# A change to a kernel

A Trainium2 kernel in Tile for eight cores. Each change is traced through the code before it is run; then its result is given, and at the end why.

## The inputs

From the reference program:

~~~python
D_MODEL = 1024
BATCH = 1
SEQ = 2048
DEPTH = 1
ATT_HEADS = 8
ATT_KV_HEADS = 2
HEAD_DIM = 64
ATT_WIDTH = ATT_HEADS * HEAD_DIM
KV_WIDTH = ATT_KV_HEADS * HEAD_DIM
IDX_HEADS = 8
IDX_DIM = 64
TOPK_MAX = 256
Q_BLOCK = 128
ROPE_THETA = 500000.0
ROPE_FRACTION = 4
HG_HEADS = 4
HG_KDIM = 128
HG_VDIM = 128
HG_FWIDTH = HG_HEADS * HG_KDIM
HG_WIDTH = HG_HEADS * HG_VDIM
CHUNK = 64
MIX_WIDTH = ATT_WIDTH + HG_WIDTH
D_FF = ((-(-8 * D_MODEL // 3) + 255) // 256) * 256
NORM_EPS = 1e-6
IN_SPLITS = (ATT_WIDTH, KV_WIDTH, KV_WIDTH, IDX_HEADS * IDX_DIM, IDX_DIM, IDX_HEADS,
             HG_FWIDTH, HG_FWIDTH, HG_WIDTH, HG_WIDTH)
IN_WIDTH = sum(IN_SPLITS)
kernel_name = "hymba_dsa_hgrn2_sandwich_layer"
_drawn_inputs = setup_float32
def setup_float32(seed: int = 0) -> dict:
    key = jax.random.key(0)
    ks = jax.random.split(key, 13)
    f32 = jnp.float32
    def w(k, shape, fan_in):
        return jax.random.normal(k, shape, f32) * (fan_in ** -0.5)
    def gain(k, shape):
        return 1.0 + 0.02 * jax.random.normal(k, shape, f32)
    return {
        "x": jax.random.normal(ks[0], (BATCH, SEQ, D_MODEL), f32),
        "norm_pre_mix": gain(ks[1], (DEPTH, D_MODEL)),
        "w_in": w(ks[2], (DEPTH, D_MODEL, IN_WIDTH), D_MODEL),
        "w_out": w(ks[3], (DEPTH, MIX_WIDTH, D_MODEL), MIX_WIDTH),
        "norm_post_mix": gain(ks[4], (DEPTH, D_MODEL)),
        "hg_lower_bound": jax.random.normal(ks[5], (DEPTH + 1, HG_FWIDTH), f32),
        "hg_out_norm": gain(ks[6], (DEPTH, HG_WIDTH)),
        "norm_pre_ffn": gain(ks[7], (DEPTH, D_MODEL)),
        "w_gate": w(ks[8], (DEPTH, D_MODEL, D_FF), D_MODEL),
        "w_up": w(ks[9], (DEPTH, D_MODEL, D_FF), D_MODEL),
        "w_down": w(ks[10], (DEPTH, D_FF, D_MODEL), D_FF),
        "norm_post_ffn": gain(ks[11], (DEPTH, D_MODEL)),
    }
def setup_float32(seed=0):
    import zlib
    import numpy as np
    out = dict(_drawn_inputs(seed))
    spreads = {}
    factors = {'norm_post_mix': 3.496,
     'hg_out_norm': 3.459,
     'norm_pre_ffn': 3.443,
     'norm_post_ffn': 4.894}
    for name, (base, spread) in spreads.items():
        noise = np.random.default_rng([zlib.crc32(name.encode()), seed]).standard_normal(out[name].shape)
        drawn = base * np.exp(spread * noise) if base else spread * noise
        out[name] = __import__('jax').numpy.asarray(drawn.astype(out[name].dtype))
    for name, factor in factors.items():
        out[name] = (out[name] * factor).astype(out[name].dtype)
    return out
def setup_inputs():
    return {k: jnp.asarray(v).astype(jnp.bfloat16) for k, v in setup_float32(0).items()}
~~~

## The kernel

This version passes the check below. Parts that the changes do not touch are left out, as marked.

~~~python
from statistics import NormalDist
import numpy as np
import ml_dtypes
import concourse.bass as bass
from concourse import mybir
FP = mybir.dt.float32
BF = mybir.dt.bfloat16
AF = mybir.ActivationFunctionType
OP = mybir.AluOpType
MYB = mybir.EngineType
ENG4 = (MYB.DVE, MYB.Activation, MYB.PE, MYB.Pool, MYB.SP)
NB, J, R = 16, 16, 8
D, DFF, NF = 1024, 2816, 22
EPS = 1e-6
SAFE = 600.0
NITER = 7
OV = (12.0, 4.0)
NR = 6
CQ, CK, CV, CQI, CKI, CWI, CHQ, CHF, CHI, CHG = 0, 512, 640, 768, 1280, 1344, 1352, 1864, 2376, 2888
def input_shard_spec():
    return {}
def _tables():
# ... lines 23 to 41 left out
        for T in range(2):
# ... lines 43 to 73 left out
def kernel(tc, ins, outs):
    nc = tc.nc
    V, A, PE, G, SY = nc.vector, nc.scalar, nc.tensor, nc.gpsimd, nc.sync
# ... lines 77 to 84 left out
    t_cm = nc.inline_tensor(np.tile(cmask_np, (4, 1)).astype(np.int32), name="tabcm")
# ... lines 86 to 98 left out
    ps = es.enter_context(tc.tile_pool(name="ps", bufs=1, space=bass.MemoryType.PSUM))
    P0 = es.enter_context(tc.tile_pool(name="p0", bufs=1))
    def b1(shape=(128, 512), dt=FP):
        return ps.tile(list(shape), dt, name="b1", tag="b1", bufs=4)
    def b2(shape=(128, 2, 512), dt=FP):
        return ps.tile(list(shape), dt, name="b2", tag="b2", bufs=2)
    xt = P0.tile([128, 2, D], BF, name="xt")
    xv = x[:, :, :].rearrange("o (b r j) d -> (o r) b j d", r=R, j=J)[bass.ds(pidA, 1)]
    for T in range(2):
        A.dma_start(out=xt[:, T, :],
                    in_=xv[:, T * 8:(T + 1) * 8].rearrange("o b j d -> (o b) j d"))
    cb = P0.tile([128, 3, 128], BF, name="cb")
    SY.dma_start(out=cb[:], in_=t_cb[:, :, :])
    ident, rot, ones = cb[:, 0, :], cb[:, 1, :], cb[:, 2, :]
    def wslice(w, a, b):
        return lambda t: SY.dma_start(out=t[:].rearrange("p (k c) -> p k c", k=8)[:, :, 0:b - a], in_=w[:, :, a:b])
    def ld_kv(t):
        v = t[:].rearrange("p (k c) -> p k c", k=8)
        SY.dma_start(out=v[:, :, 0:256], in_=w_in[:, :, CK:CQI])
        SY.dma_start(out=v[:, :, 256:328], in_=w_in[:, :, CKI:CHQ])
    def ld_wo(a):
        return lambda t: SY.dma_start(out=t[:].rearrange("p (k c) -> p k c", k=4),
                                      in_=w_out[a:a + 512].rearrange("(h p) d -> p h d", p=128))
    def ld_gu(f):
        def go(t):
            v = t[:].rearrange("p (a k c) -> p a k c", a=2, k=8)
            SY.dma_start(out=v[:, 0], in_=w_gate[:, :, f * 128:f * 128 + 256])
            SY.dma_start(out=v[:, 1], in_=w_up[:, :, f * 128:f * 128 + 256])
        return go
    def ld_dn(f):
        m = min(4, NF - f)
        return lambda t: SY.dma_start(out=t[:].rearrange("p (f c) -> p f c", f=4)[:, 0:m, :], in_=w_down[:, f:f + m, :])
# ... lines 131 to 141 left out
    Pr = es.enter_context(tc.tile_pool(name="wr", bufs=1))
    def fetch(upto):
        while len(ring) <= min(upto, len(plan) - 1):
            nm, fn = plan[len(ring)]
            t = Pr.tile([128, 4096], BF, name="wr_" + nm, tag="wr", bufs=NR)
            if nm in gates:
                A.copy(out=t[0:1, 0:1], in_=gates[nm])
            fn(t)
            ring.append(t)
    def W(nm, oldest=None):
        i = pidx_of[nm]
        base = pidx_of[oldest] if oldest else i
        fetch(max(i, min(base + NR - 1, cap[0])))
        return ring[i]
    gpre = P0.tile([128, 2, 8], BF, name="gpre")
    hgn = P0.tile([128, 4, 128], BF, name="hgn")
    hlb = P0.tile([128, 2, 4], BF, name="hlb")
    with nc.allow_non_contiguous_dma("gains by partition"):
        A.dma_start(out=gpre[:, 0, :], in_=ins["norm_pre_mix"][0].rearrange("(k p) -> p k", p=128))
    small = P0.tile([128, 32], FP, name="small")
    SY.dma_start(out=small[:], in_=t_small[bass.ds(pidS, 1)].rearrange("o p k -> (o p) k"))
    fetch(0)
    cs = P0.tile([128, 2, 256], FP, name="cs")
    SY.dma_start(out=cs[:], in_=t_cs[bass.ds(pidS, 1)].rearrange("o p c k -> (o p) c k"))
    fetch(2)
    selm = P0.tile([128, 128], BF, name="selm")
# ... lines 168 to 172 left out
    cm = P0.tile([128, 32], mybir.dt.int32, name="cm")
    SY.dma_start(out=cm[:], in_=t_cm[:, :])
    rst = P0.tile([128, 1024], BF, name="rst")
    SY.dma_start(out=rst[:], in_=t_rst[:, :])
    nhalf = P0.tile([128, 8], FP, name="nhalf")
    G.memset(nhalf[:], -0.5)
    phalf = P0.tile([128, 1], FP, name="phalf")
    G.memset(phalf[:], 0.5)
    def rstd_of(ssq, n, eps, width, nm):
        m = P0.tile([128, width], FP, name=nm + "_m")
        V.tensor_scalar(out=m[:], in0=ssq, scalar1=1.0 / n, scalar2=eps, op0=OP.mult, op1=OP.add)
        rs = P0.tile([128, width], FP, name=nm + "_r")
        G.tensor_tensor(out=rs[:], in0=m[:], in1=nhalf[:, 0:width], op=OP.pow)
        return rs
    gat = P0.tile([128, R, 514], BF, name="gat")
    gki = P0.tile([128, R, 256], BF, name="gki")
    qT = P0.tile([128, 2, 4, 256], BF, name="qT")
    G.memset(qT[64:128, 0], 0.0)
    G.memset(qT[0:64, 1], 0.0)
    qiT = P0.tile([128, 4, 256], BF, name="qiT")
    wi = P0.tile([128, 2, 8], FP, name="wi")
    gg = P0.tile([128, 4, 256], BF, name="gg")
    recv = P0.tile([128, R, 768], BF, name="recv")
    ro = [P0.tile([128, R, 128], BF, name=f"ro{T}") for T in range(2)]
    gatI, gatK = gki[:], gat[:]
    CC = tc.collective(replica_groups=groups, shared_outs=[gat[:], gki[:], recv[:], ro[0][:], ro[1][:]], sems=5)
    cc = CC.__enter__()
    attT = P0.tile([128, 4, 256], BF, name="attT")
    hgT = P0.tile([128, 4, 256], BF, name="hgT")
    lbs = P0.tile([128, 4], FP, name="lbs")
    Pidx = tc.tile_pool(name="pidx", bufs=1, reuse_waits="tile")
    pidx = Pidx.__enter__()
    S = [pidx.tile([128, 1024 * (T + 1)], FP, name=f"S{T}") for T in range(2)]
    mq = [pidx.tile([128, 1024 * (T + 1)], BF, name=f"mq{T}") for T in range(2)]
    Kt = pidx.tile([128, NB, 128], BF, name="Kt")
    Vt = pidx.tile([128, NB, 128], BF, name="Vt", tag="selT", bufs=1)
    vblks = [pidx.tile([128, 8, 4, 64], BF, name=f"vblk{i}") for i in range(2)]
    for i in range(2):
        G.memset(vblks[i][:], 0.0)
    Pl = tc.tile_pool(name="pl", bufs=1, reuse_waits="tile")
    pl = Pl.__enter__()
    h2T = pl.tile([128, 8, 256], BF, name="h2T")
    gB = pl.tile([128, 2, D], BF, name="gB")
    SY.dma_start(out=gB[:, 0, :], in_=ins["norm_post_mix"][0:1, :].partition_broadcast(128).rearrange("p o d -> p (o d)"))
    SY.dma_start(out=gB[:, 1, :], in_=ins["norm_post_ffn"][0:1, :].partition_broadcast(128).rearrange("p o d -> p (o d)"))
    Pin = tc.tile_pool(name="pin", bufs=1, reuse_waits="tile")
    pin = Pin.__enter__()
    def wv(nm, oldest=None):
        return W(nm, oldest)[:].rearrange("p (k c) -> p k c", k=8)
    hT = pin.tile([128, 8, 256], BF, name="hT")
    ssq = P0.tile([128, 8], FP, name="ssq")
    def norm_stat(src, ssq_col, nm):
        junk = pin_junk(nm)
        A.activation(out=junk[:], in_=src, func=AF.Square, accum_out=ssq[:, ssq_col:ssq_col + 1])
        return rstd_of(ssq[:, ssq_col:ssq_col + 1], D, EPS, 1, nm)
    def norm_a(src, rs, nm):
        hh = pin_junk(nm + "h")
        V.tensor_scalar(out=hh[:], in0=src, scalar1=rs[:, 0:1], scalar2=None, op0=OP.mult)
        pt = b1((128, 8, 128), BF)
        for k in range(8):
            PE.transpose(pt[:, k, :], hh[:, k * 128:(k + 1) * 128], ident)
        return pt
    def norm_b(pt, T, gain, dst):
        V.tensor_tensor(out=dst[:, :, T * 128:(T + 1) * 128], in0=pt[:],
                        in1=gain.unsqueeze(2).broadcast_to([128, 8, 128]), op=OP.mult)
    def norm_T(src, T, gain, dst, rs, nm):
        norm_b(norm_a(src, rs, nm), T, gain, dst)
    jpool = [pl]
    def pin_junk(nm):
        return jpool[0].tile([128, D], BF, name="junk", tag="junk", bufs=2)
# ... lines 243 to 246 left out
    wki = pin.tile([128, 8, 2, 64], BF, name="wki")
    nrm = [norm_a(xt[:, T, :], rs1[T], f"n1{T}") for T in range(2)]
    for T in range(2):
# ... lines 250 to 252 left out
    for T in range(2):
        V.tensor_scalar(out=mq[T][:], in0=tk[:, 0:1024 * (T + 1)], scalar1=small[:, T:T + 1], scalar2=-1e30,
                        op0=OP.is_gt, op1=OP.mult)
    def lbs_prep():
        dl = P0.tile([128, 4], FP, name="dl")
        V.tensor_tensor(out=dl[:], in0=hlb[:, 0, :], in1=hlb[:, 1, :], op=OP.subtract)
        lbsel = P0.tile([128, 4], FP, name="lbsel")
        V.tensor_tensor(out=lbsel[:], in0=dl[:], in1=small[:, 10:14], op=OP.mult)
        V.reduce_sum(out=lbs[:, 3:4], in_=lbsel[:], axis=mybir.AxisListType.X)
        A.activation(out=lbs[:, 3:4], in_=lbs[:, 3:4], func=AF.Tanh, scale=0.5)
        V.tensor_scalar(out=lbs[:, 0:1], in0=lbs[:, 3:4], scalar1=0.25, scalar2=0.75, op0=OP.mult, op1=OP.add)
        V.tensor_scalar(out=lbs[:, 1:2], in0=lbs[:, 3:4], scalar1=-0.25, scalar2=0.25, op0=OP.mult, op1=OP.add)
    def proj(cols, ptile):
        for k in range(8):
            PE.matmul(ptile, lhsT=cols(k), rhs=hT[:, k, :], start=(k == 0), stop=(k == 7))
    def rope_a(pt):
        t1 = pin.tile([128, 2, 256], BF, name="ropet", tag="ropet", bufs=2)
        V.tensor_tensor(out=t1[:, 0, :], in0=pt, in1=cs[:, 0, :], op=OP.mult)
        V.tensor_tensor(out=t1[:, 1, :], in0=pt, in1=cs[:, 1, :], op=OP.mult)
        return t1
    def rope_p(pt):
        raw = pin.tile([128, 256], FP, name="roper", tag="roper", bufs=2)
        A.copy(out=raw[:], in_=pt)
        t1 = pin.tile([128, 2, 256], BF, name="ropet", tag="ropet", bufs=2)
        G.tensor_tensor(out=t1[:, 0, :], in0=raw[:], in1=cs[:, 0, :], op=OP.mult)
        G.tensor_tensor(out=t1[:, 1, :], in0=raw[:], in1=cs[:, 1, :], op=OP.mult)
        return t1
    def rope_b(t1, dst):
        pr = b1((128, 256))
        PE.matmul(pr[:], lhsT=ident, rhs=t1[:, 0, :], start=True, stop=False)
        PE.matmul(pr[:], lhsT=rot, rhs=t1[:, 1, :], start=False, stop=True)
        if isinstance(dst, list):
            A.activation(out=dst[0][1], in_=pr[:], func=AF.Abs)
            for p_, d_ in dst[1:]:
                A.copy(out=d_, in_=pr[p_])
        else:
            A.copy(out=dst, in_=pr[:])
    def rope(pt, dst):
        rope_b(rope_a(pt), dst)
    snd = pin.tile([128, 770], BF, name="snd")
    V.memset(snd[:, 512:514], 0.0)
    kmx = P0.tile([128, 2], FP, name="kmx")
    kd2 = P0.tile([128, 2], BF, name="kd2")
    V.memset(kd2[:], 0.0)
    def gather(k, dst, src):
        n_ = cc.remote_dma_broadcast_einops(dst, src, remote_sem=cc.sems[k], repeat="R p f -> S p R f")
        cc.wait_inc(cc.sems[k], n_, acquire=[dst])
    def alltoall(k, dst, src):
        n_ = cc.remote_dma_broadcast_einops(dst, src, remote_sem=cc.sems[k], rearrange="R p S f -> S p R f")
        cc.wait_inc(cc.sems[k], n_, acquire=[dst])
# ... lines 303 to 311 left out
    for T in range(2):
# ... lines 313 to 315 left out
    V.tensor_copy(out=wi[:], in_=pw[:])
# ... lines 317 to 327 left out
    for T in range(2):
        dg = pidx.tile([128, 8, 128], BF, name="dg", tag="dg", bufs=2)
        for h in range(8):
            (G if T else V).tensor_scalar(out=dg[:, h, :], in0=ident, scalar1=wi[:, T, h:h + 1], scalar2=None, op0=OP.mult)
        dgs.append(dg)
    def kv_proj():
# ... lines 334 to 340 left out
        kj = pin.tile([128, 256], BF, name="kj")
        A.activation(out=kj[:], in_=snd[:, 0:256], func=AF.Abs)
        V.tensor_reduce(out=kmx[:, 0:1], in_=kj[:], axis=mybir.AxisListType.X, op=OP.max)
        V.tensor_copy(out=snd[:, 512:513], in_=kmx[:, 0:1])
        gather(1, gatK, snd[:, 0:514])
    aq = pin.tile([128, 4, 256], BF, name="aq")
    def q_proj():
        wqr = wv("q")
        wq = pin.tile([128, 8, 4, 2, 64], BF, name="wq")
# ... lines 350 to 363 left out
    def gate_proj():
        whg = wv("hg")
        for h in range(4):
            pq = b1((128, 256))
            proj(lambda k: whg[:, k, 128 * h:128 * (h + 1)], pq[:])
            A.activation(out=gg[:, h, :], in_=pq[:], func=AF.Silu)
            yield
    wk = [pidx.tile([128, 8], FP, name=f"wk{T}") for T in range(2)]
    steps = pidx.tile([128, 2, NITER + 1], FP, name="steps")
    mid = [pidx.tile([128, 1], FP, name=f"mid{T}") for T in range(2)]
    tau = [pidx.tile([128, 1], FP, name=f"tau{T}") for T in range(2)]
    bst = [pidx.tile([128, 2 * (T + 1), 6], FP, name=f"bn{T}") for T in range(2)]
    def index_all():
        todo = [(T, c, hp) for T in range(2) for c in range(2 * (T + 1)) for hp in range(4)]
        rls, accs = {}, {}
        for i_ in range(len(todo) + 2):
            if i_ < len(todo):
# ... lines 381 to 386 left out
                rl = pidx.tile([128, 2, 512], BF, name="rl", tag="rl", bufs=4)
                if (i_ % 2 == 0) if T == 0 else (i_ % 3 != 1):
                    A.activation(out=rl[:], in_=pz[:], func=AF.Relu)
                else:
                    V.tensor_scalar(out=rl[:], in0=pz[:], scalar1=0.0, scalar2=None, op0=OP.max)
                rls[i_] = rl
            if i_ >= 2:
# ... lines 394 to 397 left out
                for s in range(2):
                    PE.matmul(acc[:], lhsT=dgs[T][:, 2 * hp + s, :], rhs=rls[i_ - 2][:, s, :],
                              start=(hp == 0 and s == 0), stop=(hp == 3 and s == 1))
                if hp == 3:
                    V.bn_stats(out=bst[T][:, c, :], in_=acc[:])
# ... lines 403 to 407 left out
    def index_stats(T):
        st = bst[T]
        mv = pidx.tile([128, 2], FP, name=f"mv{T}")
        V.bn_aggr(out=mv[:], in_=st[:].rearrange("p a b -> p (a b)"))
        sd = pidx.tile([128, 4], FP, name=f"sd{T}")
        G.tensor_tensor(out=sd[:, 0:1], in0=mv[:, 1:2], in1=phalf[:], op=OP.pow)
        V.tensor_scalar(out=sd[:, 0:1], in0=sd[:, 0:1], scalar1=1.001, scalar2=1e-20, op0=OP.mult, op1=OP.add)
        V.tensor_scalar(out=sd[:, 1:2], in0=small[:, 2 + T:3 + T], scalar1=sd[:, 0:1], scalar2=None, op0=OP.mult)
        V.tensor_scalar(out=sd[:, 2:3], in0=small[:, 4 + T:5 + T], scalar1=sd[:, 0:1], scalar2=None, op0=OP.mult)
        lo, hi, A_, Ac = (wk[T][:, i:i + 1] for i in (0, 1, 2, 3))
        V.tensor_tensor(out=lo, in0=mv[:, 0:1], in1=sd[:, 1:2], op=OP.subtract)
        V.tensor_tensor(out=hi, in0=mv[:, 0:1], in1=sd[:, 2:3], op=OP.add)
        V.tensor_tensor(out=A_, in0=sd[:, 0:1], in1=small[:, 26 + T:27 + T], op=OP.mult)
        V.tensor_scalar(out=wk[T][:, 3:5], in0=small[:, 28 + 2 * T:30 + 2 * T], scalar1=sd[:, 0:1], scalar2=None, op0=OP.mult)
        V.tensor_scalar(out=mid[T][:], in0=small[:, 24 + T:25 + T], scalar1=sd[:, 0:1], scalar2=mv[:, 0:1], op0=OP.mult, op1=OP.add)
        V.tensor_scalar(out=mid[T][:], in0=mid[T][:], scalar1=lo, scalar2=hi, op0=OP.max, op1=OP.min)
    NA, NSPLIT = (1024, 768), 6
    def topk(T):
# ... lines 426 to 428 left out
        def count(rnd):
            na = NA[T] if T == 0 or rnd < NSPLIT else 0
            cv = ca = None
            if na:
                ca = pidx.tile([128, 1], FP, name=f"ca{T}", tag=f"ca{T}", bufs=2)
                A.activation(out=jk[:, 0:na], in_=S[T][:, 0:na], func=AF.Sign, scale=-1.0, bias=mid[T][:], accum_out=ca[:])
            if na < n:
                cv = pidx.tile([128, 1], FP, name=f"cv{T}", tag=f"cv{T}", bufs=2)
# ... lines 437 to 441 left out
        def total(c):
            ca, cv, na, how = c
            if cv is None:
                return ca
            if ca is not None:
                V.scalar_tensor_tensor(out=cv[:], in0=ca[:], scalar=-0.5, in1=cv[:], op0=OP.mult, op1=OP.add)
            return cv
        def small_tile(nm, dt=FP):
            return pidx.tile([128, 1], dt, name=f"{nm}{T}", tag=f"{nm}{T}", bufs=2)
# ... lines 451 to 469 left out
        V.tensor_tensor(out=w[:], in0=hi, in1=lo, op=OP.subtract)
        V.tensor_scalar(out=steps[:, T, 0:NITER], in0=small[:, 16:16 + NITER], scalar1=w[:], scalar2=None, op0=OP.mult)
        V.tensor_tensor(out=mid[T][:], in0=lo, in1=steps[:, T, 0:1], op=OP.add)
# ... lines 473 to 483 left out
    def rec_proj():
        sa = pin.tile([128, 2, 4, 768], BF, name="sa")
# ... lines 486 to 501 left out
    def tview(off, hf):
        return recv[:, :, off + hf * 128:off + hf * 128 + 128].rearrange("p r (b j) -> p b r j", j=J)
    def o4(ap):
        return ap.rearrange("p (b r j) -> p b r j", r=R, j=J)
    sig, sn = [], []
    def hgrn_prep():
        sg, sb = W("sig", "hg")[:].bitcast(FP), W("sn", "hg")[:].bitcast(FP)
        for hf in range(2):
            a, b_ = sg[:, hf * 1024:(hf + 1) * 1024], sb[:, hf * 1024:(hf + 1) * 1024]
            A.activation(out=o4(a), in_=tview(256, hf), func=AF.Tanh, scale=0.5)
            sn.append(a)
            sig.append(b_)
        yield
        A.activation(out=lbs[:, 2:3], in_=lbs[:, 1:2], func=AF.Ln, scale=2.0)
        for hf in range(2):
            A.activation(out=sig[hf], in_=sn[hf], func=AF.Ln, scale=lbs[:, 1:2], bias=lbs[:, 0:1])
        yield
    def weave(a, *others):
        for _ in a:
            for o in others:
                next(o, None)
    def drain(*gs):
        for g in gs:
            for _ in g:
                pass
    def step(g, n=1):
        for _ in range(n):
            next(g, None)
    rp, qp, gp, ia, t0, t1 = rec_proj(), q_proj(), gate_proj(), index_all(), topk(0), topk(1)
    kvp = kv_proj()
    Vb = pidx.tile([128, NB, 2, 65], BF, name="Vb")
    G.memset(Vb[:, :, :, 64:65], 1.0)
    def vb_make():
        for dst, off in ((Vt, 256), (Kt, 0)):
            G.tensor_copy(out=dst[:].rearrange("p b (r j) -> p b r j", j=J),
                          in_=gat[:, :, off:off + 256].rearrange("p r (b j) -> p b r j", j=J))
        for q in range(2):
            pt = b1((128, 8, 128), BF)
            for b in range(8):
                PE.transpose(pt[:, b, :], Vt[:, q * 8 + b, :], ident)
            V.tensor_copy(out=Vb[:, q * 8:(q + 1) * 8, :, 0:64], in_=pt[:].rearrange("p b (g d) -> p b g d", g=2))
            yield
    vb = vb_make()
    lastv = [None]
    def bound():
        with tc.issue_after(lastv[0].ins):
            V.tensor_reduce(out=kmx[:, 1:2], in_=gat[:, :, 512], axis=mybir.AxisListType.X, op=OP.max)
        for g in range(2):
            V.tensor_copy(out=kd2[64 * g:64 * g + 64, g:g + 1], in_=kmx[64 * g:64 * g + 64, 1:2])
        pb = b1((128, 2, 4, 2))
        for T in range(2):
            for h in range(4):
                PE.matmul(pb[:, T, h, :], lhsT=aq[:, h, T * 128:(T + 1) * 128], rhs=kd2[:], start=True, stop=True)
        bd = pidx.tile([128, 2], BF, name="bd")
        V.tensor_reduce(out=bd[:, 0:1], in_=pb[:].rearrange("p t h g -> p (t h g)"), axis=mybir.AxisListType.X, op=OP.max)
        yield
        pf = b1((1, 128))
        PE.matmul(pf[:], lhsT=bd[:, 0:1], rhs=ident, start=True, stop=True)
        V.tensor_reduce(out=flagf[:], in_=pf[:], axis=mybir.AxisListType.X, op=OP.max)
        V.tensor_scalar(out=flagi[:], in0=flagf[:], scalar1=SAFE, scalar2=None, op0=OP.is_gt)
        yield
    flagf = P0.tile([1, 1], FP, name="flagf")
    flagi = P0.tile([1, 1], mybir.dt.int32, name="flagi")
    bnd = bound()
    hp_ = hgrn_prep()
    for k, _ in enumerate(ia):
        if k in (3, 5):
            step(kvp)
        if k >= 11 and k % 3 == 2:
            step(t0)
    rounds = [[rp, rp], [rp, rp], [rp, rp, rp], [qp, qp, qp], [qp, qp, qp, gp], [gp, gp, gp, hp_], [hp_, vb, vb, bnd, bnd]]
    for r in rounds:
        step(t1)
        step(t0)
        for g in r:
            step(g)
    drain(kvp, qp, rp, gp, vb, t0)
    Pin.__exit__(None, None, None)
    fetch(pidx_of["hg"] + NR)
    Ph = tc.tile_pool(name="ph", bufs=1, reuse_waits="tile")
    ph = Ph.__enter__()
    ablks = [ph.tile([128, 8, 128], BF, name=f"ablk{i}") for i in range(2)]
    for i in range(2):
        G.memset(ablks[i][:], 0.0)
    hx = {}
    R0 = ph.tile([128, 64], FP, name="R0")
    G.memset(R0[:], 0.0)
    tl_ = ph.tile([128, 65], FP, name="tl_")
    G.memset(tl_[:, 0:1], 0.0)
    decs = ph.tile([128, 65], FP, name="decs")
    dz = ph.tile([128, 4, 16], FP, name="dz")
    G.memset(dz[:], 0.0)
    G.memset(decs[:, 64:65], 0.0)
    def hpre(hf):
        vblk, ablk = vblks[hf], ablks[hf]
        vdup = ph.tile([128, 8, 128], BF, name="vdup", tag="vdup", bufs=2)
        hvt = ph.tile([128, 8, 128], BF, name="hvt", tag="hvt", bufs=1)
        G.tensor_copy(out=hvt[:].rearrange("p b (r j) -> p b r j", j=J), in_=tview(512, hf))
        yield
        for q in range(2):
            pv = b1((128, 4, 128), FP)
            for g in range(4):
                PE.matmul(pv[:, g, :], lhsT=hvt[:, q * 4 + g, :], rhs=selm[:], start=True, stop=True)
            A.copy(out=vdup[:, q * 4:q * 4 + 4, :], in_=pv[:])
        yield
        for j in range(4):
            G.tensor_copy(out=vblk[32 * j:32 * j + 32, :, j, :], in_=vdup[32 * j:32 * j + 32, :, 0:64])
        bb = ph.tile([128, 32, 32], FP, name="bb")
        V.tensor_tensor_scan(out=bb[:].rearrange("p a b -> p (a b)"), data0=rst[:], data1=sig[hf], initial=0.0,
                             op0=OP.mult, op1=OP.add)
        yield
        bm = ph.tile([128, 32], FP, name="bm", tag="bm", bufs=2)
        V.tensor_copy(out=bm[:], in_=bb[:, :, 15])
        dd = bb
        V.tensor_tensor(out=dd[:], in0=bb[:], in1=bm[:].unsqueeze(2).broadcast_to([128, 32, 32]), op=OP.subtract)
        V.tensor_scalar(out=dd[:], in0=dd[:], scalar1=-80.0, scalar2=80.0, op0=OP.max, op1=OP.min)
        V.tensor_copy(out=tl_[:, hf * 32 + 1:hf * 32 + 33], in_=dd[:, :, 31])
        db = ph.tile([128, 32], FP, name="db", tag="db", bufs=2)
        V.tensor_tensor(out=db[:], in0=bm[:], in1=tl_[:, hf * 32:hf * 32 + 32], op=OP.add)
        e1 = ph.tile([128, 1024], BF, name="e1", tag="e1", bufs=2)
        e2 = ph.tile([128, 1024], BF, name="e2", tag="e2", bufs=2)
        df = dd[:].rearrange("p a b -> p (a b)")
        A.activation(out=e1[:], in_=df, func=AF.Exp)
        A.activation(out=e2[:], in_=df, func=AF.Exp, scale=-1.0, bias=lbs[:, 2:3])
        A.activation(out=decs[:, hf * 32:hf * 32 + 32], in_=db[:], func=AF.Exp)
        yield
        qt, kt = e1, e2
        V.tensor_tensor(out=o4(qt[:]), in0=tview(0, hf), in1=o4(e1[:]), op=OP.mult)
        V.scalar_tensor_tensor(out=kt[:], in0=sn[hf], scalar=1.0, in1=e2[:], op0=OP.subtract, op1=OP.mult)
        for q in range(2):
            c0 = hf * 32 + q * 16
            V.tensor_copy(out=dz[:, hf * 2 + q, 0:15], in_=decs[:, c0 + 1:c0 + 16])
        yield
        pkn = b1((128, 8, 128), BF)
        for g in range(8):
            PE.transpose(pkn[:, g, :], kt[:, g * 128:(g + 1) * 128], ident)
        kn = ph.tile([128, 8, 128], BF, name="kn", tag="kn", bufs=2)
        A.copy(out=kn[:], in_=pkn[:])
        pas = []
        for q in range(2):
            pa = b1((128, 4, 128), FP)
            for g in range(4):
                gs = slice((q * 4 + g) * 128, (q * 4 + g + 1) * 128)
                PE.matmul(pa[:, g, :], lhsT=kt[:, gs], rhs=qt[:, gs], start=True, stop=True)
            for j in range(4):
                sl = slice(32 * j, 32 * j + 32)
                V.copy_predicated(out=ablk[sl, q * 4:q * 4 + 4, sl], mask=cm[sl, :].unsqueeze(1).broadcast_to([32, 4, 32]),
                                  data=pa[sl, :, sl])
        hx[hf] = (qt, kn, vdup, vblk, ablk)
        yield
    hst, hso = {}, {}
    def hA(gi):
        hf, q = gi // 2, gi % 2
        qt, kn, vdup, vblk, ablk = hx[hf]
        dec = ph.tile([128, 32, 16], FP, name="dec", tag="dec", bufs=1)
        G.tensor_copy(out=dec[:], in_=dz[:, gi, :].unsqueeze(1).broadcast_to([128, 32, 16]))
        pus = []
        for vh in range(2):
            pu = b1((128, 32, 16), FP)
            for g in range(4):
                PE.matmul(pu[:, :, g * 4:(g + 1) * 4].rearrange("p v c -> p c v"),
                          lhsT=kn[:, q * 4 + g, :], rhs=vblk[:, q * 4 + g, :, vh * 32:vh * 32 + 32],
                          start=True, stop=True, skip_group_check=True)
            pus.append(pu)
        hst[gi] = [pus, dec]
    def hB(gi):
        pus, dec = hst[gi]
        Rb = ph.tile([128, 64], BF, name="Rb", tag="Rb", bufs=2)
        if gi > 0:
            V.tensor_scalar(out=R0[:], in0=R0[:], scalar1=decs[:, gi * 16:gi * 16 + 1], scalar2=None, op0=OP.mult)
            V.tensor_copy(out=Rb[:], in_=R0[:])
            for vh in range(2):
                V.tensor_tensor(out=pus[vh][:, :, 0], in0=pus[vh][:, :, 0], in1=R0[:, vh * 32:vh * 32 + 32], op=OP.add)
        Sb = ph.tile([128, 64, 16], BF, name="Sb", tag="Sb", bufs=2)
        for vh in range(2):
            vs = slice(vh * 32, vh * 32 + 32)
            pu = pus[vh]
            V.tensor_tensor_scan(out=Sb[:, vs, :].rearrange("p v c -> p (v c)"), data0=pu[:].rearrange("p v c -> p (v c)"),
                                 data1=dec[:].rearrange("p v c -> p (v c)"), initial=0.0, op0=OP.add, op1=OP.mult)
        if gi < 3:
            for vh in range(2):
                vs = slice(vh * 32, vh * 32 + 32)
                V.tensor_tensor(out=R0[:, vs], in0=pus[vh][:, :, 15], in1=Sb[:, vs, 14], op=OP.add)
        hst[gi] = [Rb, Sb]
    def hC(gi):
        hf, q = gi // 2, gi % 2
        qt, kn, vdup, vblk, ablk = hx[hf]
        Rb, Sb = hst[gi]
        if q == 0:
            hso[hf] = b1((128, 4, 128), FP)
        po = hso[hf]
        pq_ = slice(64 * q, 64 * q + 64)
        for g in range(4):
            PE.matmul(po[pq_, g, :], lhsT=vdup[:, q * 4 + g, 0:64], rhs=ablk[:, q * 4 + g, :],
                      start=(g == 0), stop=False, skip_group_check=True)
        for c in range(16):
            if gi == 0 and c == 0:
                continue
            PE.matmul(po[pq_, c // 4, (c % 4) * 32:(c % 4) * 32 + 32],
                      lhsT=Rb[:] if c == 0 else Sb[:, :, c - 1],
                      rhs=qt[:, (q * 16 + c) * 32:(q * 16 + c + 1) * 32], start=False, stop=(c == 15),
                      skip_group_check=True)
    def hD(hf):
        so = ph.tile([128, R, 128], BF, name="so", tag="so", bufs=2)
        po = hso[hf]
        for q in range(2):
            pq_ = slice(64 * q, 64 * q + 64)
            for s in range(2):
                dst = so[64 * s:64 * s + 64, :, 64 * q:64 * q + 64].rearrange("p r (b j) -> p b r j", j=J)
                src = po[pq_].rearrange("p b (r j) -> p b r j", j=J)
                if s == 0:
                    A.mul(out=dst, in_=src, mul=-0.5)
                else:
                    V.tensor_scalar(out=dst, in0=src, scalar1=-0.5, scalar2=None, op0=OP.mult)
        alltoall(3 + hf, ro[hf][:], so[:])
    def finish(T):
        def oh(s):
            return ro[T][64 * s:64 * s + 64, 4 * s:4 * s + 4, :]
        sq = pidx.tile([128, 4, 128], BF, name="sq", tag="sq")
        for s in range(2):
            (G if s and T == 0 else V).tensor_tensor(out=sq[64 * s:64 * s + 64], in0=oh(s), in1=oh(s), op=OP.mult)
        yield
        pss = b1((128, 4))
        for h in range(4):
            PE.matmul(pss[:, h:h + 1], lhsT=sq[:, h, :], rhs=cb[:, 2, 0:1], start=True, stop=True)
        yield
        rso = rstd_of(pss[:], 128, EPS, 4, f"rso{T}")
        yield
        dgo = pidx.tile([128, 4, 128], BF, name="dgo", tag="dgo")
        for h in range(4):
            V.tensor_scalar(out=dgo[:, h, :], in0=ident, scalar1=rso[:, h:h + 1], scalar2=None, op0=OP.mult)
        yield
        pbc = b1((128, 4, 128))
        for h in range(4):
            PE.matmul(pbc[:, h, :], lhsT=hgn[:, h, :], rhs=dgo[:, h, :], start=True, stop=True)
        yield
        tl = slice(T * 128, (T + 1) * 128)
        V.tensor_tensor(out=gg[:, :, tl], in0=pbc[:], in1=gg[:, :, tl], op=OP.mult)
        for s in range(2):
            pr_ = slice(64 * s, 64 * s + 64)
            V.tensor_tensor(out=hgT[pr_, :, tl], in0=gg[pr_, :, tl], in1=oh(s), op=OP.mult)
        yield
    def attention(T):
        n = 128 * (T + 1)
        nb = 8 * (T + 1)
        selT = pidx.tile([128, 8, 128], BF, name="selT0") if T == 0 else pidx.tile([128, 16, 128], BF, name="selT", tag="selT", bufs=1)
        mneg = mq[T]
        V.tensor_scalar(out=mneg[:], in0=S[T][:], scalar1=tau[T][:], scalar2=-1e9, op0=OP.is_lt, op1=OP.mult)
        for q in range(nb // 8):
            pt = b1((128, 8, 128), BF)
            for b in range(8):
                PE.transpose(pt[:, b, :], mneg[:, 128 * (q * 8 + b):128 * (q * 8 + b) + 128], ident)
            V.tensor_copy(out=selT[:, q * 8:(q + 1) * 8, :], in_=pt[:])
        yield
        rc = pidx.tile([128, 2, 4], FP, name="rc")
        att = pidx.tile([128, 8, 64], BF, name="att", tag="att")
        jobs = [(g, b) for g in range(2) for b in range(0, nb, 2)]
        prev = None
        pOs = {}
        for k in range(len(jobs) + 1):
            if k < len(jobs):
                g, b = jobs[k]
                lo = 64 if b - 8 * T >= 4 else 0
                m = 128 - lo
                pS = b2()
                for i_ in range(2):
                    PE.matmul(pS[:, i_, 0:4 * m].rearrange("p (h q) -> p h q", h=4),
                              lhsT=Kt[:, b + i_, :],
                              rhs=qT[:, g, :, T * 128 + lo:T * 128 + 128], start=True, stop=False)
                    PE.matmul(pS[:, i_, 0:4 * m].rearrange("p (h q) -> p h q", h=4), lhsT=ident,
                              rhs=selT[:, b + i_, lo:128].unsqueeze(1).broadcast_to([128, 4, m]), start=False, stop=True)
                Pt = pidx.tile([128, 2, 512], BF, name="Pt", tag="rl", bufs=4)
                A.activation(out=Pt[:, :, 0:4 * m], in_=pS[:, :, 0:4 * m], func=AF.Exp, scale=0.125)
            if prev is not None:
                pg_, pb, pP, plo, pm_ = prev
                if pb == 0:
                    pOs[pg_] = b1((128, 4, 65))
                pO = pOs[pg_]
                for i_ in range(2):
                    for h in range(4):
                        PE.matmul(pO[plo:128, h, :], lhsT=pP[:, i_, h * pm_:h * pm_ + pm_], rhs=Vb[:, pb + i_, pg_, :],
                                  start=(pb + i_ == 0 and h == 0), stop=(pb + i_ == nb - 1 and h == 3),
                                  skip_group_check=True)
                if pb == nb - 2:
                    V.reciprocal(out=rc[:, pg_, :], in_=pO[:, :, 64])
                    V.tensor_tensor(out=att[:, pg_ * 4:pg_ * 4 + 4, :], in0=pO[:, :, 0:64],
                                    in1=rc[:, pg_, :].unsqueeze(2).broadcast_to([128, 4, 64]), op=OP.mult)
            if k < len(jobs):
                prev = (g, b, Pt, lo, m)
                yield
        pt = b1((128, 4, 128), BF)
        for k in range(4):
            PE.transpose(pt[:, k, :], att[:, 2 * k:2 * k + 2, :].rearrange("p a d -> p (a d)"), ident)
        A.copy(out=attT[:, :, T * 128:(T + 1) * 128], in_=pt[:])
    PoL = []
    def attention_max():
        for T in range(2):
            n = 1024 * (T + 1)
            ats = pidx.tile([128, 8, 64], BF, name="ats", tag="att")
            for h8 in range(8):
                g, h = h8 // 4, h8 % 4
                sc = S[T]
                for c in range(n // 512):
                    cl = slice(512 * c, 512 * c + 512)
                    ps_ = b1()
                    PE.matmul(ps_[:], lhsT=qT[:, g, h, T * 128:T * 128 + 128], rhs=Kt[:, 4 * c:4 * c + 4, :],
                              start=True, stop=False)
                    PE.matmul(ps_[:], lhsT=ident, rhs=mq[T][:, cl], start=False, stop=True)
                    V.tensor_copy(out=sc[:, cl], in_=ps_[:])
                mx = pidx.tile([128, 2], FP, name="mx", tag="mx", bufs=1)
                V.tensor_reduce(out=mx[:, 0:1], in_=sc[:, 0:n], axis=mybir.AxisListType.X, op=OP.max)
                V.tensor_scalar(out=mx[:, 1:2], in0=mx[:, 0:1], scalar1=-0.125, scalar2=None, op0=OP.mult)
                po_ = b1((128, 65))
                for c in range(n // 512):
                    pe = pidx.tile([128, 2, 512], BF, name="pe", tag="rl", bufs=4)
                    A.activation(out=pe[:, 0, :], in_=sc[:, 512 * c:512 * c + 512], func=AF.Exp, scale=0.125, bias=mx[:, 1:2])
                    pt = b1((128, 4, 128), BF)
                    for b in range(4):
                        PE.transpose(pt[:, b, :], pe[:, 0, b * 128:(b + 1) * 128], ident)
                    A.copy(out=pe[:, 1, :], in_=pt[:].rearrange("p b q -> p (b q)"))
                    for b in range(4):
                        PE.matmul(po_[:], lhsT=pe[:, 1, b * 128:(b + 1) * 128], rhs=Vb[:, 4 * c + b, g, :],
                                  start=(c == 0 and b == 0), stop=(c == n // 512 - 1 and b == 3))
                V.reciprocal(out=mx[:, 0:1], in_=po_[:, 64:65])
                V.tensor_scalar(out=ats[:, h8, :], in0=po_[:, 0:64], scalar1=mx[:, 0:1], scalar2=None, op0=OP.mult)
            pt = b1((128, 4, 128), BF)
            for k in range(4):
                PE.transpose(pt[:, k, :], ats[:, 2 * k:2 * k + 2, :].rearrange("p a d -> p (a d)"), ident)
            A.copy(out=attT[:, :, T * 128:(T + 1) * 128], in_=pt[:])
    def post_norm(pm, T, gidx, dst, col, eps, nm):
        junk = pin_junk(nm)
        A.activation(out=junk[:], in_=pm, func=AF.Square, accum_out=ssq[:, col:col + 1])
        rs = rstd_of(ssq[:, col:col + 1], D, eps, 1, nm)
        tmp = PoL[0].tile([128, D], FP, name="pntmp", tag="pntmp", bufs=2)
        V.scalar_tensor_tensor(out=tmp[:], in0=pm, scalar=rs[:, 0:1], in1=gB[:, gidx, :], op0=OP.mult, op1=OP.mult)
        V.tensor_tensor(out=dst if dst is not None else tmp[:], in0=tmp[:], in1=xt[:, T, :], op=OP.add)
        return tmp
    nst = [P0.tile([128, 8], FP, name=f"nst{T}") for T in range(2)]
    def rstd_into(T, src, k, n):
        V.tensor_scalar(out=nst[T][:, k:k + 1], in0=src, scalar1=1.0 / n, scalar2=EPS, op0=OP.mult, op1=OP.add)
        G.tensor_tensor(out=nst[T][:, k + 1:k + 2], in0=nst[T][:, k:k + 1], in1=nhalf[:, 0:1], op=OP.pow)
        return nst[T][:, k + 1:k + 2]
    def wouts():
        return [W(f"wo{a}", "wo0")[:].rearrange("p (k c) -> p k c", k=4) for a in range(2)]
    def out_mm(T, pm, ks, wo):
        for c in range(2):
            for k in ks:
                src = attT[:, k, :] if k < 4 else hgT[:, k - 4, :]
                PE.matmul(pm[c][:], lhsT=src[:, T * 128:(T + 1) * 128],
                          rhs=wo[k // 4][:, k % 4, c * 512:(c + 1) * 512], start=(k == 0), stop=(k == 7))
    def out_sq(T, pm):
        junk = pin_junk(f"pm{T}")
        for c in range(2):
            A.activation(out=junk[:, c * 512:(c + 1) * 512], in_=pm[c][:], func=AF.Square, accum_out=nst[T][:, c:c + 1])
    def out_rs(T, col, k):
        V.tensor_tensor(out=nst[T][:, col:col + 1], in0=nst[T][:, col:col + 1], in1=nst[T][:, col + 1:col + 2], op=OP.add)
        rstd_into(T, nst[T][:, col:col + 1], k, D)
    def out_x1(T, pm, cs=(0, 1)):
        x1 = S[T][:, 0:D]
        junk = pin_junk(f"n2{T}")
        for c in cs:
            cl = slice(c * 512, (c + 1) * 512)
            V.scalar_tensor_tensor(out=x1[:, cl], in0=pm[c][:], scalar=nst[T][:, 3:4], in1=gB[:, 0, cl], op0=OP.mult, op1=OP.mult)
            V.tensor_tensor(out=x1[:, cl], in0=x1[:, cl], in1=xt[:, T, cl], op=OP.add)
            A.activation(out=junk[:, cl], in_=x1[:, cl], func=AF.Square, accum_out=nst[T][:, 6 + c:7 + c])
    def outproj(T):
        wo = wouts()
        pm = [b1((128, 512)) for _ in range(2)]
        out_mm(T, pm, range(4), wo)
        yield
        out_mm(T, pm, range(4, 8), wo)
        yield
        out_sq(T, pm)
        yield
        out_rs(T, 0, 2)
        yield
        out_x1(T, pm)
        yield
        out_rs(T, 6, 4)
        yield
    def pre_ffn(T):
        pt = norm_a(S[T][:, 0:D], nst[T][:, 5:6], f"n2{T}")
        yield
        norm_b(pt, T, gpre[:, 1, :], h2T)
        yield
    NU = 5
    actA = recv[:].rearrange("p r f -> p (r f)")[:, 0:2 * NF * 128].rearrange("p (t f n) -> p t f n", t=2, f=NF)
    def up_half(T, f):
        gu = W(f"gu{f}", "gu0")[:].rearrange("p (a k c) -> p a k c", a=2, k=8)
        pg = b2((128, 2, 512))
        for i in range(2):
            for a in range(2):
                for k in range(8):
                    PE.matmul(pg[:, i, a * 128:a * 128 + 128], lhsT=gu[:, a, k, i * 128:i * 128 + 128],
                              rhs=h2T[:, k, T * 128:T * 128 + 128], start=(k == 0), stop=(k == 7))
        yield
        th = pl.tile([128, 256], FP, name="th", tag="th", bufs=2)
        th_ = th[:].rearrange("p (i n) -> p i n", i=2)
        A.activation(out=th_, in_=pg[:, :, 0:128], func=AF.Silu)
        yield
        V.tensor_tensor(out=actA[:, T, f:f + 2, :], in0=th_, in1=pg[:, :, 128:256], op=OP.mult)
        yield
    def ffn_up():
        for f in range(2 * NU, NF):
            gu = W(f"gu{f - f % 2}")[:].rearrange("p (a k c) -> p a k c", a=2, k=8)
            fc = slice((f % 2) * 128, (f % 2) * 128 + 128)
            pg = b1((128, 2, 256))
            for a in range(2):
                for k in range(8):
                    PE.matmul(pg[:, a, 0:256], lhsT=gu[:, a, k, fc], rhs=h2T[:, k, :], start=(k == 0), stop=(k == 7))
            th = pl.tile([128, 256], FP, name="th", tag="th", bufs=2)
            A.activation(out=th[:], in_=pg[:, 0, 0:256], func=AF.Silu)
            V.tensor_tensor(out=actA[:, :, f, :], in0=th[:].rearrange("p (t n) -> p t n", t=2),
                            in1=pg[:, 1, 0:256].rearrange("p (t n) -> p t n", t=2), op=OP.mult)
    ov = out[:, :, :].rearrange("o (b r j) d -> (o r) b j d", r=R, j=J)
    def ffn_down(T):
        pm = b2((128, 1024))
        for f in range(NF):
            wd = W(f"dn{f - f % 4}", "dn0")[:].rearrange("p (f c) -> p f c", f=4)
            for c in range(2):
                PE.matmul(pm[:, c * 512:(c + 1) * 512], lhsT=actA[:, T, f, :],
                          rhs=wd[:, f % 4, c * 512:(c + 1) * 512], start=(f == 0), stop=(f == NF - 1))
        post_norm(pm[:], T, 1, xt[:, T, :], 6 + T, EPS, f"pf{T}")
    def output(T):
        for c in range(2):
            ev = land[T][c]
            cl = slice(c * 512, (c + 1) * 512)
            with tc.collective(replica_groups=groups, shared_outs=[ev], sems=1, stream=f"out{c}") as co:
                (rs_,) = co.sems
                n_ = co.remote_dma_broadcast_einops(ev, xt[:, T, cl], remote_sem=rs_, repeat="R p f -> S p R f")
                co.wait_inc(rs_, n_, acquire=[ev])
            for r in range(R):
                (SY if r % 2 else A).dma_start(out=ov[r, T * 8:(T + 1) * 8, :, cl], in_=ev[:, r, :])
    def chain(*gs):
        for g in gs:
            yield from g
    a0, a1 = attention(0), attention(1)
    p0, p1 = hpre(0), hpre(1)
    drain(hp_)
    for k in range(99):
        with tc.high_priority():
            if next(t1, 0) == 0:
                break
        step(p0, 2)
        step(a0, 2)
        step(p1)
    with tc.high_priority():
        step(a1)
    drain(p0)
    MS = tc.manual_schedule(engines={MYB.DVE, MYB.Activation, MYB.PE, MYB.Pool})
    MS.__enter__()
    drain(a0)
    flag = nc.values_load(flagi[0:1, 0:1], engines=ENG4, min_val=0, max_val=1)
    f0, f1, o0, n0 = finish(0), finish(1), outproj(0), pre_ffn(0)
    fns = dict(A=hA, B=hB, C=hC, D=hD)
    gens = dict(a=a1, p=p1, f=f0, g=f1, o=o0)
    for op in ("a A0 p a B0 p A1 a C0 B1 a p a A2 C1 B2 D0 a A3 C2 B3 a C3 D1 a f f a f f a f o a f o "
               "a o g a o g a g o a g g a g o").split():
        if len(op) == 2:
            fns[op[0]](int(op[1]))
        else:
            step(gens[op])
    drain(p1, f0)
    tc.mark_branch_hint_location("slow", engines=ENG4)
    drain(a1)
    pm1, wo = [b1((128, 512)) for _ in range(2)], wouts()
    out_mm(1, pm1, range(4), wo)
    step(n0)
    out_mm(1, pm1, range(4, 8), wo)
    drain(f1, o0, n0)
    MS.__exit__(None, None, None)
    CC.__exit__(None, None, None)
    Ph.__exit__(None, None, None)
    es2 = contextlib.ExitStack()
    Po = es2.enter_context(tc.tile_pool(name="po", bufs=1, reuse_waits="tile"))
    PoL.append(Po)
    land = [[gat[:, :, 0:512] if (T, c) == (0, 0) else Po.tile([128, R, 512], BF, name=f"land{T}{c}")[:] for c in range(2)] for T in range(2)]
    with tc.If(flag > 0, preferred_fallthrough_block=True, label="slow"):
        attention_max()
        drain(outproj(0))
        drain(pre_ffn(0))
        out_mm(1, pm1, range(8), wo)
    MS = tc.manual_schedule(engines={MYB.DVE, MYB.Activation, MYB.PE, MYB.Pool})
    MS.__enter__()
    u0, u1 = [[up_half(T, f) for f in range(0, 2 * NU, 2)] for T in range(2)]
    n1 = pre_ffn(1)
    out_sq(1, pm1)
    step(u0[0], 2)
    out_rs(1, 0, 2)
    step(u0[1])
    out_x1(1, pm1, (0,))
    step(u0[0])
    step(u0[2])
    step(u0[1])
    out_x1(1, pm1, (1,))
    step(u0[1])
    step(u0[3])
    out_rs(1, 6, 4)
    step(u0[2])
    step(n1)
    step(u0[2])
    step(u0[4])
    step(u0[3])
    step(n1)
    drain(u0[3])
    G.tensor_copy(out=xt[:, 0, :], in_=S[0][:, 0:D])
    G.tensor_copy(out=xt[:, 1, :], in_=S[1][:, 0:D])
    for k in range(NU):
        step(u1[k])
        if k:
            drain(u1[k - 1])
        else:
            drain(u0[4])
    drain(u1[NU - 1])
    MS.__exit__(None, None, None)
    ffn_up()
    for T in range(2):
        ffn_down(T)
        output(T)
    es2.close()
    Pl.__exit__(None, None, None)
    Pidx.__exit__(None, None, None)
    es.close()
~~~

## The check

Each version is built for the chip and then run in the instruction-level simulator with its race detector on. The run must end, and the outputs must be finite and agree with the reference within bounds. A version can fail by a data race, a semaphore race, a deadlock, NaN or inf, wrong values, a read of memory that it has not written, or a refusal by the build. The simulator fills memory that was never written with NaN and refuses most reads of bytes that still belong to an earlier tile. Tile gives a tile its slot at its first write; tiles of one tag take their slots in the order in which the code first writes them, while other ready work may be reordered; a deadlock over slots is found when the kernel is built.

## Change 1, to the kernel above

~~~diff
--- before.py
+++ after.py
@@ -719,7 +719,7 @@
             return ro[T][64 * s:64 * s + 64, 4 * s:4 * s + 4, :]
         sq = pidx.tile([128, 4, 128], BF, name="sq", tag="sq")
         for s in range(2):
-            (G if s and T == 0 else V).tensor_tensor(out=sq[64 * s:64 * s + 64], in0=oh(s), in1=oh(s), op=OP.mult)
+            V.tensor_tensor(out=sq[64 * s:64 * s + 64], in0=oh(s), in1=oh(s), op=OP.mult)
         yield
         pss = b1((128, 4))
         for h in range(4):
@@ -955,8 +955,8 @@
     f0, f1, o0, n0 = finish(0), finish(1), outproj(0), pre_ffn(0)
     fns = dict(A=hA, B=hB, C=hC, D=hD)
     gens = dict(a=a1, p=p1, f=f0, g=f1, o=o0)
-    for op in ("a A0 p a B0 p A1 a C0 B1 a p a A2 C1 B2 D0 a A3 C2 B3 a C3 D1 a f f a f f a f o a f o "
-               "a o g a o g a g o a g g a g o").split():
+    for op in ("a A0 p a B0 p A1 a C0 B1 a p a A2 C1 B2 D0 a A3 C2 B3 f a C3 D1 a f a f f a f g a f g a g o a g g o "
+               "a g o a o a o o").split():
         if len(op) == 2:
             fns[op[0]](int(op[1]))
         else:
~~~

### Trace

1. Hunk 1: in `finish`, the `sq` half with s=1, T=0 moves from G to V. It touches `ro[0]` and tag `sq` (pidx, one slot). Hunk 2: the op string is reordered. The first `f` now precedes `C3 D1`, the `g` steps interleave with the late `f` steps, and `o` starts later. This touches b1 (4 banks), tags `sq` and `dgo`, `ro`, `hgT`, `wo` and `nst`.

2. Are the generators still advanced equally? The new string has `a` 16 times, 6 before A3 and 10 after. `f` occurs 1+1+2+1+1=6 times, `g` 1+1+1+2+1=6 and `o` 1+1+1+1+2=6. `finish` has 6 yields and `outproj` has 6. `attention(1)` has one selT yield, taken before the loop, and 16 job yields; `drain(a1)` then runs k=16. The old string also gives 16, 6, 6, 6. The `p`, A and B positions do not change.

3. Is the new V operand set legal? `sq[64:128]` and `oh(1)` at 64:128 are SBUF. Both inputs are the same access pattern, so they start in one quadrant, and the two-quadrant hazard of the Trainium skill's VectorE page does not arise. Shapes are 64x4x128 on both sides. This closes.

4. Who writes `ro[0]` before the earlier f1? The order is `... C1 B2 D0 a A3 C2 B3 f`. D0 runs `alltoall(3 + hf, ro[hf][:], so[:])`, which ends in `cc.wait_inc(cc.sems[k], n_, acquire=[dst])` with dst `ro[0]`. The acquire precedes f1 in program order, so both V halves depend on it. The first g comes after D1, whose acquire covers `ro[1]`.

5. Could V stalling at f1 lock the cores? f1 needs every core's D0 send. That send needs `so`, from an A and a V instruction over hso[0], fed by C0 and C1. All of these are before f1 in each core's order. No D0 depends on C3, D1 or a later step. V waits while a7 and C3 proceed on PE and A; D1's V half follows once the data lands. Pool no longer has a `sq` instruction. No cycle.

6. Do the single-slot tags cycle? After B3 the order is f1, f2, f3 f4, f5 g1, f6 g2, g3 o1, g4 g5 o2, g6 o3, o4, o5 o6. `sq` is read last by f2's `pss` matmuls and rewritten at g1, which is later. `dgo` is read last by f5's `pbc` matmuls and rewritten at g4. Each release lies before the next first write.

7. Do b1 tiles exceed four? Step a_i is k=i-1, so pO for g=0 lives a2..a9 and for g=1 from a10 to the drain.
   - A0: 2; a2: 3; B0 leaves 1; A1: 3; C0: 4; B1 leaves 2.
   - p with `pkn`, `pa`, `pa`: 4 at most once the `pkn` copy, already emitted, frees its bank; then 2.
   - A2: 4; B2: 2; D0: 1; A3: 3; C2: 4; B3: 2; f1 adds none; D1: 1.
   - f2 `pss`: 2; a9 frees pO: 1; f3: 0; a10: 1; f5 `pbc`: 2; f6: 1; g2: 2; g3: 1.
   - o1 takes two `pm`: 3. g5 `pbc`: 4. g6: 3. o6: 1.
   - The drain frees pO and takes `pt`; then pm1 takes two and n0 one, at most 4 in all.
   
   The peak is exactly four, and no fifth tile needs a reader further down a queue. Each live tile has its own bank, so no bank conflict arises between two of them.

8. Does outproj(0) find its inputs? o1 reads `attT` for T=0, written by `drain(a0)`. o2 contracts `hgT[:, k-4, 0:128]`, written by f6, which precedes o2. g6 writes columns 128:256, read by `out_mm(1, pm1, range(4, 8), wo)` after the loop. `gg` columns split by `tl` likewise. This closes.

9. Does the moved `wouts()` upset the weight ring? `W("wo0")` fetches later than before, while no step between uses another weight. The `sig`/`sn` tiles end before the last `p`, and so long before. The plan and gates are left out and are not guessed at; the call order of W is unchanged.

10. Is the tail of o sound? o3 writes nst 0:2, o4 reads them and writes 3, o5 reads 3, o6 sums 6 and 7, n0 reads 5. `S[0]` is overwritten at o5, after attention(0) made `mneg`. `junk` has two slots: o3, o5, then n0 after o3's use. Closed.

11. No fault is found. The riskiest access is f1's V read of `ro[0]` before D1, closed by D0's `wait_inc(... acquire=[dst])`; next is the fourth b1 bank at g5, closed by the `pss` read in g3. The forecast is a pass.

Verdict before the run: it passes the check (chance of passing: 91 in 100).

### Result

The version passed the check.

## Why change 1 passed

A near version read memory that it had not written, or went out of bounds:

~~~text
concourse.bass_interp.WorkerFailure: Worker process crashed during simulation: 1 (exit code 1), 2 (exit code 1), 3 (exit code 1), 4 (exit code 1), 5 (exit code 1), 6 (exit code 1), 7 (exit code 1), 8 (exit code 1)
Worker 1 raised RuntimeError: Attempt to read data for sbuf tensor nst0_1086 (id: 191) accessed memory that's uninitialized
(The other workers' errors are in this exception's `raised`, and on stderr.)
~~~

From that version to this one:

~~~diff
--- before.py
+++ after.py
@@ -957,5 +957,5 @@
     gens = dict(a=a1, p=p1, f=f0, g=f1, o=o0)
     for op in ("a A0 p a B0 p A1 a C0 B1 a p a A2 C1 B2 D0 a A3 C2 B3 f a C3 D1 a f a f f a f g a f g a g o a g g o "
-               "a g o a o a o").split():
+               "a g o a o a o o").split():
         if len(op) == 2:
             fns[op[0]](int(op[1]))
~~~

The easiest place to break is the number of `o` tokens. `outproj` has six yields, and its last piece, `out_rs(0, 6, 4)` for T=0, writes `nst[0]` columns 4 and 5 through `rstd_into`. After the loop, `step(n0)` runs the first part of `pre_ffn(0)`, which reads `nst[T][:, 5:6]` in `norm_a`. That call stands before `drain(f1, o0, n0)`, so the drain cannot supply a missing piece in time.

This version's string has six `o` tokens, ending in `a g o a o a o o`. Column 5 is therefore written in program order before it is read, and Tile orders the read after the write.

The near version ends in `a g o a o a o` and has five. Its fifth `o` runs `out_x1(0, pm)`; `out_rs` with k=4 is left to the drain, behind the read. A read that comes first in program order has no earlier write to wait for, so the simulator found `nst0_1086` uninitialized, the very tensor named by `nst{T}` with T=0. The rule comes from the code's order and from the check, which fails a read of memory that the version has not written.

The earlier `f` is also safe: D0's `cc.wait_inc(cc.sems[k], n_, acquire=[dst])` makes later reads of `ro[0]` wait.

On a chip. No chip run of this version is shown, and a pass in the simulator leaves that open.

The trace in hindsight. The forecast was right. Step 2 decided it by counting six `o` tokens against the six yields; step 10 supplied the other half, that o6 sums columns 6 and 7 and n0 reads column 5. Recounted, the string gives 16 `a`, 6 `f`, 6 `g` and 6 `o`, and the peak of four b1 tiles holds. One detail of step 5 is short: it gives `so` an A and a V instruction, but `hD` loops over q and s and issues two of each; its argument does not change, since all four stand before f1. Step 11 ranked the `ro[0]` read and the fourth bank as riskiest, while the near run broke at the `o` count. Step 7's placing of `pkn` at one `p` depends on how often the loop over `t1` ran, which rests on the partly left-out `topk`. The pass settles, for the simulator, the doubts on slots and on the moved `ro[0]` read.

To carry over. When a hand-written order string that steps generators is rearranged, count each letter against that generator's yields, and check which fixed steps after the loop read the last piece's output before any drain runs it.
